# A change to a kernel

A Trainium2 kernel in Tile. Each change is traced through the code before it is run; then its result is given, and at the end why.

## The inputs

From the reference program:

~~~python
D_MODEL = 1024
BATCH = 1
SEQ = 512
DEPTH = 1
DEC_BATCH = 8
DEC_SEQ = 1
PAST_LEN = 2048
PAGE_SIZE = 128
N_HEADS = 16
HEAD_DIM = D_MODEL // N_HEADS
N_KV_HEADS = 4
GROUP = N_HEADS // N_KV_HEADS
KV_W = N_KV_HEADS * HEAD_DIM
D_CONV = D_MODEL
CONV_WIDTH = 31
D_FF = 4 * D_MODEL
CMP_STRIDE = 16
CMP_LEN = 2 * CMP_STRIDE
SLC_BLOCK = 64
SLC_RATIO = SLC_BLOCK // CMP_STRIDE
N_SEL = 16
WINDOW = 512
NSA_Q_BLOCK = 16
EPS = 1e-6
IN_SIZES = (2 * D_CONV, N_HEADS * HEAD_DIM) + (KV_W,) * 6 + (3 * N_HEADS, D_MODEL, D_MODEL)
IN_OFFSETS = tuple(int(v) for v in np.cumsum(IN_SIZES)[:-1])
D_IN = sum(IN_SIZES)
F32 = jnp.float32
kernel_name = "hybrid_conformer_nsa_decode_step"
~~~

The reference program's inputs, by name, type and shape:

~~~text
x_prompt: float32 [1, 512, 1024]
x_sample: float32 [8, 1, 1024]
cache_cmp_kv: float32 [1, 160, 128, 2, 4, 64]
cache_slc_kv: float32 [1, 160, 128, 2, 4, 64]
state_win_kv: float32 [1, 8, 512, 2, 4, 64]
state_conv: float32 [1, 8, 30, 1024]
page_table: int32 [8, 16]
ln1_g: float32 [1, 1024]
w_in: float32 [1, 1024, 6704]
cmp_pos: float32 [1, 32, 2, 64]
cmp_w: float32 [1, 32, 2]
cmp_w1: float32 [1, 2, 64, 64]
cmp_w2: float32 [1, 2, 64, 64]
conv_w: float32 [1, 31, 1024]
conv_b: float32 [1, 1024]
conv_ln_g: float32 [1, 1024]
conv_ln_b: float32 [1, 1024]
w_conv_pw: float32 [1, 1024, 1024]
w_out: float32 [1, 1024, 1024]
ln2_g: float32 [1, 1024]
w_up: float32 [1, 1024, 4096]
w_down: float32 [1, 4096, 1024]
lnf_g: float32 [1024]
~~~

## The kernel

This version passes the check below. Parts that the changes do not touch are left out, as marked.

~~~python
from contextlib import ExitStack, nullcontext
import numpy as np
import concourse.bass as bass
import concourse.tile as tile
from concourse import mybir
from concourse.bass import ds
from concourse._compat import with_exitstack
F32 = mybir.dt.float32
F32R = mybir.dt.float32r
I32 = mybir.dt.int32
AF = mybir.ActivationFunctionType
OP = mybir.AluOpType
AX = mybir.AxisListType
PSUM = bass.MemoryType.PSUM
P = 128
NP_ = 512
NB = 8
T = NP_ + NB
HT = T - 2 * P
HS = (slice(0, 2 * P), slice(2 * P, T))
D = 1024
KD = D // P
NH = 16
NKV = 4
HD = 64
CW = 31
FF = 4096
EPS = 1e-6
FILL = 3000
TL_S = True
SGX, KTS_B, SG_B, U1, Y1, UP1 = 3, 5, 4, 2, 4, 4
SC_D = (1, 2)
# ... lines 33 to 35 left out
PP_B, PT_B, BM_B = 4, 3, 1
SORDER = (8, 9, 0, 1, 2, 3, 4, 5, 6, 7)
LOW2 = "vector"
CG_B, QK_B = 4, 2
CONV_D = (0, 1, 2, 3, 4, 5, 6, 7)
CONV_S, W_V2 = (), 20
PT_A = (0, 1)
PRI_C, PRI_S, PRI_V, W_V = 2000, 500, 100, 56
GF_E = lambda nc: nc.gpsimd
PARTS = ((0, 4), (4, 6), (6, 8))
CA_D = (0, 1, 2, 3, 4, 5, 6, 7)
PRI_N, PO_B, TMP_B = 300, 2, 4
PRI_H, PRI_U, CV1 = 300, 100, 8
WR_B = 3
DUP_E = lambda nc: nc.scalar
PFIRST, ST_B, CS_B = True, 4, 7
U_AT, V_AT = 108, 121
U_EARLY = (20, 36, 44, 62)
POOL_P, PROJ_D = True, False
GA1, W_G, PRI_G = 1, 2, 500
W_P, W_D, W_S, W_D2, W_C, W_U = 55, 55, 120, 40, 300, 20
WIN_E = lambda nc: nc.gpsimd
XF = False
LOW_D = 6
P_AT = 5
SQ_D, WARM, EARLY = (), 20, 2
NORDER = "q0 q1 s02 m0 m1 t0 t1 r0 q2 q4 q3 s25 m4 m2 t4 m3 t2 t3"
PACK = 5000
GA_AT, GC_AT = (0, 1, 3, 5, 7, 8, 9, 10), (11, 12, 13, 14, 15, 16, 17, 18)
SYNC = mybir.DependencyInfo(mybir.DependencyClass.Sync, mybir.DependencyReason.DATA)
BIG = 1e30
FLOOR = 1e25
QS = -(HD ** -0.5)
SLOPES = np.power(np.float32(2.0), (-8.0 * np.arange(1, NH + 1, dtype=np.float32) / NH).astype(np.float32)).astype(np.float32)
C_U = 0
C_Q = 2048
C_KC, C_VC, C_KS, C_VS, C_KW, C_VW = (3072 + 256 * i for i in range(6))
C_NG = 4608
C_GC = 4656
C_GA = 5680
def shape_constants():
# ... lines 77 to 100 left out
    c["scb"] = np.tile(scb, (4, 1)).astype(f)
# ... lines 102 to 122 left out
def hybrid_layer(ctx: ExitStack, tc: tile.TileContext, I, C, O):
# ... lines 124 to 136 left out
    def f32(ap):
        return ap.bitcast(F32)
    def area(name, bufs=1, side="left"):
        st = ExitStack()
        return st, st.enter_context(tc.tile_pool(name=name, bufs=bufs, side=side, reuse_waits="tile"))
    consts = ctx.enter_context(tc.tile_pool(name="consts", bufs=1))
    keep_s, keep = area("keep")
    wt_s, wts = area("wts", bufs=2)
    tm_s, temps = area("temps", bufs=TMP_B)
    hp_s, hp = area("hp")
    ck_s, ckp = area("ck")
    plp_s, plp = area("plp")
    PS = {}
    def phase(key, name, bufs):
        st = ctx.enter_context(ExitStack())
        pool_ = st.enter_context(tc.tile_pool(name=name, bufs=1, space=PSUM, reuse_waits="tile"))
        for tag, n in bufs.items():
            PS[tag] = pool_, n
        PS[key] = st
    def pstile(shape, name, tag):
        pool_, n = PS[tag]
        return pool_.tile(shape, F32, name=name, tag=tag, bufs=n)
    def psd(name="psd"):
        return pstile([P, HT], name, "psd")
    def pss(shape, name="pss"):
        return pstile(shape, name, "pss")
    def pst(shape, name="pst"):
        return pstile(shape, name, "pst")
    def psj(shape, name="psj"):
        return pstile(shape, name, "psd" if PROJ_D else "pst")
    def psp(shape, name="psp"):
        return pstile(shape, name, "psp")
    def pso(shape, name="pso"):
        return pstile(shape, name, "pso")
    def psx(shape, name="psx"):
        return pstile(shape, name, "psx")
    def psn(shape=(P, HT), name="psn"):
        return pstile(list(shape), name, "psn" if "psn" in PS else "psd")
    def psy(shape, name="psy"):
        return pstile(shape, name, "psy")
    phase("d", "psd", {"psd": 2})
    phase("x", "ps1", PS1)
    def const(shape, name, dt=F32):
        return consts.tile(shape, dt, name=name)
    def hold(shape, name, dt=F32):
        return keep.tile(shape, dt, name=name)
    ini, init = area("init")
    def once(shape, name, dt=F32):
        return init.tile(shape, dt, name=name)
    def bcast(ap, n):
        return bass.AP(tensor=ap.tensor, offset=ap.offset, ap=[[0, P], [1, n]])
    def newton(r, v, tmp):
        dve.tensor_mul(tmp, r, r)
        dve.tensor_mul(tmp, tmp, v)
        dve.tensor_scalar(tmp, tmp, -0.5, 1.5, op0=OP.mult, op1=OP.add)
        dve.tensor_mul(r, r, tmp)
# ... lines 193 to 200 left out
    def xload(j):
        nc.sync.dma_start(xts[j] if j < 4 else xts[j][:NB], xp[P * j:P * j + P] if j < 4 else xs)
# ... lines 203 to 217 left out
    gic = ckp.tile([P, NB, 4, 2], I32, name="gic")
# ... lines 219 to 221 left out
    wpa = ckp.tile([P, 4, 2, 32], F32, name="wpa")
    wpb = ckp.tile([P, 2, P], F32, name="wpb")
# ... lines 224 to 226 left out
    w1bd = ckp.tile([P, 2, P], F32, name="w1bd")
    w2bd = ckp.tile([P, 2, P], F32, name="w2bd")
# ... lines 229 to 231 left out
    dist = plp.tile([P, 568], F32, name="dist")
# ... lines 233 to 238 left out
    def first_loads():
        nc.sync.dma_start(cwr, I["conv_w"][0])
        nc.sync.dma_start(wp, I["cmp_w"][0])
        for r in range(2):
            nc.sync.dma_start(pos2[:, :, r], I["cmp_pos"][0])
        for i, n in enumerate(("ln2_g", "conv_b", "conv_ln_g", "conv_ln_b")):
            nc.sync.dma_start(vr[8 * i:8 * i + 8], I[n][0].rearrange("(k p) -> k p", p=P))
    def small_loads():
        cw_ = I["cmp_w"]
        for s in range(2):
            nc.sync.dma_start(wq[:, s], bass.AP(tensor=cw_.tensor, offset=cw_.offset + 32 * s, ap=[[0, 32], [8, 4], [1, 8]]))
        nc.sync.dma_start(wqb, bass.AP(tensor=cw_.tensor, offset=cw_.offset + 32, ap=[[0, 8], [2, 16], [1, 2]]))
        for s in range(2):
            nc.sync.dma_start(w1bd[64 * s:64 * s + 64, :, 64 * s:64 * s + 64], I["cmp_w1"][0].rearrange("j d e -> d j e"))
            nc.sync.dma_start(w2bd[64 * s:64 * s + 64, :, 64 * s:64 * s + 64], I["cmp_w2"][0].rearrange("j e f -> e j f"))
        nc.sync.dma_start(dist, C["dist"])
# ... lines 255 to 278 left out
    def gather(cache, ix, g):
        return pool.indirect_dma_start(out=g.rearrange("p r f -> p (r f)"), out_offset=None, in_=cache,
                                in_offset=bass.IndirectOffsetOnAxis(ap=ix, axis=0))
    def norm1():
        def squares(j):
            n = P if j < 4 else NB
            if j in SQ_D:
                dve.scalar_tensor_tensor(sqs[0][:n], xts[j][:n], 1.0, xts[j][:n], op0=OP.mult, op1=OP.mult,
                                         accum_out=ss[:n, j:j + 1])
            else:
                act.activation(sqs[1][:n], xts[j][:n], AF.Square, accum_out=ss[:n, j:j + 1])
        def stats(c):
            dve.tensor_scalar(rs[:, 1, c], ss[:, c], 1.0 / D, EPS, op0=OP.mult, op1=OP.add)
            act.activation(rs[:, 0, c], rs[:, 1, c], AF.Sqrt)
            dve.reciprocal(rs[:, 0, c], rs[:, 0, c])
            newton(rs[:, 0, c], rs[:, 1, c], rs[:, 2, c])
        def scale(j):
            n = P if j < 4 else NB
            return dve.scalar_tensor_tensor(xts[j][:n], xts[j][:n], rs[:n, 0, j:j + 1], g1b[:n], op0=OP.mult, op1=OP.mult)
        def turn(j):
            n = P if j < 4 else NB
            for kk in range(2):
                ps = (pss if j % 2 else pst)([P, 4, P])
                for k in range(4):
                    c = (4 * kk + k) * P
                    pe.transpose(ps[:, k, :n], xts[j][:n, c:c + P], ident[:n, :n])
                oh = hH[:, 4 * kk:4 * kk + 4, P * j:P * j + n]
                act.copy(oh, ps[:, :, :n])
                last = dve.tensor_sub(hL[:, 4 * kk:4 * kk + 4, P * j:P * j + n], ps[:, :, :n], f32(oh))
            return last
        def rows():
            pt4 = pta.rearrange("p b (i a) -> p (b i) a", a=4)
            dve.tensor_tensor(pt4, pti.rearrange("p b (i a) -> p (b i) a", a=4), iof[:, None, 22:26].to_broadcast([P, 4 * NB, 4]),
                              op=OP.mult)
            dve.tensor_reduce(ptc.rearrange("p b i -> p (b i)"), pt4, axis=AX.X, op=OP.add)
            for rh in range(2):
                dve.tensor_scalar(gic[:, :, :, rh], ptc, 64.0, iof[:, 20 + rh:21 + rh], op0=OP.mult, op1=OP.add)
            pt2 = pta.rearrange("p (t u) a -> p t (u a)", u=2)
            dve.tensor_tensor(pt2, pti.rearrange("p (t u) a -> p t (u a)", u=2), iof[:, None, 26:58].to_broadcast([P, 4, 32]), op=OP.mult)
            dve.tensor_reduce(ptf[:, :4], pt2, axis=AX.X, op=OP.add)
            dve.tensor_scalar(gib, ptf[:, :4], 128.0, iof[:, 58:59], op0=OP.mult, op1=OP.add)
# ... lines 320 to 341 left out
    hH = hp.tile([P, KD, T], F32R, name="hH", tag="H")
    hL = hp.tile([P, KD, T], F32R, name="hL", tag="L")
    early, ends = {}, []
    LOW, loaded = [pool], []
    RAW = [wts, WR_B]
    def wfetch(w, pieces, r0=0, start=False):
        raws = []
        for h in range(2):
            if start:
                raw = once([P, KD // 2, P], f"wraw{pieces[0][0]}{h}")
            else:
                raw = RAW[0].tile([P, KD // 2, P], F32, name="wraw", tag="raw", bufs=RAW[1])
# ... lines 354 to 360 left out
    def wload(w, pieces, r0=0, low=None, ins=None):
        raws = early.pop(pieces[0][0], None) or wfetch(w, pieces, r0)
        o = sum(n for c, n in pieces)
        wh = wts.tile([P, KD, P], F32R, name="wh")
        wl = wts.tile([P, KD, P], F32R, name="wl")
        for h, raw in enumerate(raws):
            a, b = wh[:, KD // 2 * h:KD // 2 * h + KD // 2, :o], wl[:, KD // 2 * h:KD // 2 * h + KD // 2, :o]
            act.copy(a, raw[:, :, :o])
            with after(ins):
                lo = (low or (dve if 2 <= len(loaded) < LOW_D else LOW[0])).tensor_tensor(b, raw[:, :, :o], f32(a), op=OP.subtract)
            if ins and h == 0:
                tc.add_manual_dep(lo.ins, ins.ins.name, SYNC, reason="scaled")
        loaded.append(wh)
        return wh, wl
    def after(ins):
        return tc.issue_after(ins.ins) if ins else nullcontext()
    def packed(makers, *ready_):
        with tc.high_priority(offset=PACK):
            for n, make in enumerate(makers):
                mm = make()
                for i in ready_ if n == 0 else ():
                    tc.add_manual_dep(mm.ins, i.ins.name, SYNC, reason="packed")
        return mm
    def dense(wh, wl, aH, aL, evac, n=P, ins=None, halves=(0, 1)):
        for hf in halves:
            c = HS[hf]
            ps = psd()[:, :c.stop - c.start]
            for k in range(KD):
                with after(ins):
                    pe.matmul(ps[:n], wh[:, k, :n], aH[:, k, c], start=(k == 0), stop=False)
                pe.matmul(ps[:n], wh[:, k, :n], aL[:, k, c], start=False, stop=False)
                end = pe.matmul(ps[:n], wl[:, k, :n], aH[:, k, c], start=False, stop=(k == KD - 1))
            ends.append(end)
            evac(hf, c, ps)
    def pcols(hf):
        return 2 * P * hf, 2 * P
    Qz = hold([P, 2, NB, 32], "Qz")
    pool.memset(Qz, 0.0)
    KX = hold([P, 2, 16], "KX")
    news = hold([P, 2, 256], "news")
    gtok = ckp.tile([P, 4, 48], F32, name="gtok")
# ... lines 402 to 404 left out
    ckD = plp.tile([P, NKV, 32], F32, name="ckD")
    VcD = plp.tile([P, NKV, HD], F32, name="VcD")
    VcZ = plp.tile([P, 4, HD], F32, name="VcZ")
    pool.memset(VcZ, 0.0)
    compK = ckp.tile([P, 2, NB, P], F32, name="compK")
    compV = ckp.tile([P, NB, 256], F32, name="compV")
# ... lines 411 to 414 left out
    def temp(name):
        return temps.tile([P, T], F32, name=name, tag="temp")
    QC, KV, built = {}, {}, set()
    def cmp_kv(ap):
        kvc = attnT[:, 4:]
        kvs = ys[:, :4]
        wc = ap.tile([P, 32, 2], F32, name="wc")
# ... lines 422 to 424 left out
            def ev(hf, c, ps):
                p0, n = pcols(hf)
                act.copy(kvc[:, f, p0:p0 + n], ps[:, :n])
                if hf == 1:
                    dve.tensor_copy(kvs[:, f], ps[:, n:])
# ... lines 430 to 443 left out
        pa_ = ap.tile([P, 512], F32, name="pf", tag="a")
# ... lines 445 to 480 left out
        def ev(hf, c, ps):
            act.activation(ngT[:48, c], ps[:48], AF.Tanh, scale=0.5)
# ... lines 483 to 495 left out
    def project(g):
        while g > 1 and g - 2 not in built:
            yield
        t4 = qk("qkv")
# ... lines 500 to 504 left out
        def q_evac(t):
            def ev(hf, c, ps):
                j = 2 * g + t
                act.activation(qc[:, t, c], ps, AF.Copy, scale=qscale[:, j:j + 1])
                if hf == 1:
                    for s in range(2):
                        act.activation(Qz[64 * s_:64 * s_ + 64, half, :, 4 * g + 2 * t + s], ps[64 * s:64 * s + 64, 2 * P:], AF.Copy, scale=QS)
            return ev
# ... lines 513 to 545 left out
    def build_k(g, ap):
        kw = KV[g][0]
        ks = ap.tile([P, 32 + NP_], F32, name="ks", bufs=2)
        for e in range(2):
            a, o = slice(64 * e, 64 * e + 64), slice(64 - 64 * e, 128 - 64 * e)
            KR[g, e, e], KR[g, e, 1 - e] = kw[a], ks[a]
            if g > 0:
                DUP_E(nc).dma_start(ks[a, 32:], kw[o, 32:32 + NP_])
            else:
                (act.copy if e else dve.tensor_copy)(ks[a, 32:], kw[o, 32:32 + NP_])
        if g > 0:
            add_ck(g)
    def add_ck(g):
        for e in range(2):
            act.copy(KR[g, e, 1][:, :32], ckD[64 * e:64 * e + 64, g])
    def attend(g, ap):
        while g not in QC:
            yield
        if g == 0:
            build_k(0, ap)
            yield
        for pr in range(2):
# ... lines 568 to 575 left out
            cphs, cst = [], None
            def score(r, e, i, ps, bias, ph, st):
                v = dve.tensor_tensor_reduce(out=ph, in0=ps, in1=bias, scale=slope[e], scalar=FLOOR, op0=OP.add, op1=OP.min,
                                             accum_out=st[:, 0, e, i:i + 1])
                if r >= 0:
                    HV.append(v)
                act.activation(ph, ph, AF.Exp, scale=-1.0, bias=st[:, 0, e, i:i + 1], accum_out=st[:, 1, e, i:i + 1])
                last_read[e] = v
            def weights(r, st):
                sm, rr = st[:, 1], st[:, 2]
                c = 16 * (r + 1) + 4 * g + 2 * pr
                dve.tensor_scalar(sm, sm, 1e-30, None, op0=OP.max)
                dve.reciprocal(rr, sm)
                dve.tensor_mul(rr, rr, gtok[:, :, c:c + 2].rearrange("p t e -> p e t"))
                return rr
            for r in (0, 1, -1):
                if r < 0:
                    while "cmp" not in built:
                        yield
                if r == (1 if ride else -1):
                    cst = ap.tile([P, 3, 2, 4], F32, name="st", bufs=ST_B)
                    cphs = [ap.tile([P, 4, 32], F32, name="pc", bufs=2) for e in range(2)]
                if r >= 0:
                    phs = []
                    st = ap.tile([P, 3, 2, 4], F32, name="st", bufs=ST_B)
                    for e in range(2):
                        pp = ap.tile([P, 1280], F32, name="pp", bufs=PP_B)
                        phs.append([pp[:, 64 * i * (i + 1):64 * (i + 1) * (i + 2)] for i in range(4)])
                    x = 32 if r == 1 and ride else 0
                    for step in ((0, 1), (2,), (3,)):
                        pb = [pss([P, 512]) for e in range(2)]
                        mms, reads = [], []
                        for i in step:
                            nk, xi, o = P * (i + 1), x if i < 3 else 0, P + x if i == 1 else 0
                            for e in range(2):
                                ps = pb[e][:, o:o + xi + nk]
                                mms.append(lambda ps=ps, e=e, i=i, xi=xi, nk=nk: pe.matmul(
                                    ps, rq(e, i), KR[g, e, r][:, 32 - xi:32 + nk], start=True, stop=True))
                                reads.append((r, e, i, ps[:, xi:], dbase[:, 384 - P * i:512], phs[e][i], st))
                                if xi:
                                    reads.append((-1, e, i, ps[:, :32], dcmp[i], cphs[e][:, i], cst))
# ... lines 617 to 633 left out
                if pr == 1 and g + 1 < NKV:
                    while g + 1 not in KV:
                        yield
                    if r == 0:
                        build_k(g + 1, ap)
                while "gates" not in built:
                    yield
                if r < 0:
# ... lines 642 to 649 left out
                    pt = ap.tile([P, 512], F32, name="pt", bufs=PT_B)[:, :2 * P].rearrange("p (e q) -> p e q", e=2)
# ... lines 651 to 655 left out
                    continue
                rr = weights(r, st)
                for e in range(2):
                    for i in range(4):
# ... lines 660 to 664 left out
                for js in ((0,), (1,), (2, 3)):
                    pts, cps = [], []
                    for e in range(2):
# ... lines 668 to 674 left out
                        pt = ap.tile([P, 512], F32, name="pt", bufs=PT_B)
# ... lines 676 to 687 left out
    def pool_cache(pp):
        ps_ = psp if POOL_P else pst
        for b in range(NB):
            po = psp([P, 2, 256])
            if b % 2 == 0:
                bd = pp.tile([P, 1, 512], F32, name="bd")
                gather(cache_b, gib[:, b // 2:b // 2 + 1], bd)
            for rh in range(2):
                gs, gd = [], []
                for i in range(4):
                    g = pp.tile([P, 2, 512], F32, name="cg", bufs=CG_B)
                    gd.append(gather(cache_c, gic[:, b, i, rh:rh + 1], g))
                    gs.append(g)
                while len(ends) <= P_AT:
                    yield
                with after(ends[P_AT] if b + rh == 0 else None):
# ... lines 704 to 711 left out
            acc = pp.tile([P, 512], F32, name="acc", tag="a")
# ... lines 713 to 716 left out
            pl = pp.tile([P, 2, 256], F32, name="pl", tag="a")
# ... lines 718 to 720 left out
            for j in range(2):
                ps = ps_([P, 256])
                pe.matmul(ps, w1bd[:, j], pl[:, j], start=True, stop=True)
                hid = pp.tile([P, 256], F32, name="hidc", bufs=1)
# ... lines 725 to 737 left out
    def sample_cmp(bp, msk, oC):
        bt = lambda shape, name: bp.tile(shape, F32, name=name)
# ... lines 740 to 804 left out
    class Sample:
        def __init__(self, sp, gp, msk, oC):
            self.sp, self.gp, self.msk, self.oC = sp, gp, msk, oC
            t = lambda sh, n, p=sp: p.tile(sh, F32, name=n)
            self.acc = t([P, 2 * NB + 4, P], "sacc")
            self.st = t([P, 2, 2 * NB + 4], "sst")
            self.sn = t([32, 2, NB], "snew")
            for n, sh, p in (("sb_slc", [P, 4, P], gp), ("sb_win", [P, 4, P], gp), ("sels", [P, 97], sp)):
                setattr(self, n, p.tile(sh, F32, name=n, tag="bm", bufs=BM_B) if n == "sb_win" else t(sh, n, p))
                nc.sync.dma_start(getattr(self, n), C[n])
        def first(self):
            ps = psx([32, NB, 2])
            for b in range(NB):
                for h in range(2):
                    pe.matmul(ps[:, b], Qz[:, h, b], KX[:, h, b:b + 9:8], start=(h == 0), stop=(h == 1))
            dve.tensor_copy(self.sn.rearrange("p s b -> p b s"), ps)
            yield
        def rows(self):
            self.n = n = getattr(self, "n", SGX - 1) + 1
            if n % (SGX + SG_B) < SGX:
                return UY["sgx"].tile([P, 4, 512], F32, name="sg", tag="sgx", bufs=SGX)
            return self.gp.tile([P, 4, 512], F32, name="sg", bufs=SG_B)
        def cached(self, b, q):
            g = self.rows()
            gather(cache_s, gix[:, b, q:q + 1], g)
            return g
        def window(self, b):
            if UY["pre"]:
                return UY["pre"].pop(0)
            g = self.rows()
            WIN_E(nc).dma_start(g, state_win[b].rearrange("(p r) f -> p r f", r=4))
            return g
        def attend(self, col):
            sp, st = self.gp, self.st
            if col < NB:
                bias = sp.tile([P, 4, P], F32, name="bm", tag="bm", bufs=BM_B)
# ... lines 841 to 845 left out
            for e in range(2):
# ... lines 847 to 849 left out
                for i in range(2):
# ... lines 851 to 854 left out
                    for h in range(2):
                        kt = sp.tile([P, 512], F32, name="kts", tag="kts", bufs=KTS_B)
# ... lines 857 to 865 left out
                t = sp.tile([P, 512], F32, name="tq", tag="kts", bufs=KTS_B)
                dve.tensor_tensor_reduce(out=t, in0=pq, in1=bias.rearrange("p r k -> p (r k)"), scale=1.0,
                                         scalar=FLOOR, op0=OP.add, op1=OP.min, accum_out=st[:, 0, at:at + 1])
                act.activation(t, t, AF.Exp, scale=-1.0, bias=st[:, 0, at:at + 1], accum_out=st[:, 1, at:at + 1])
                for r in range(4):
                    pe.transpose(pq[:, P * r:P * r + P], t[:, P * r:P * r + P], ident)
# ... lines 872 to 878 left out
        def finish(self):
            st, sn = self.st, self.sn
            t = lambda sh, n: self.sp.tile(sh, F32, name=n)
            a8, aw = t([32, 2, NB, 8], "a8"), t([32, 2, NB, 2], "aw")
            for n in range(4):
                q = slice(32 * n, 32 * n + 32)
                for e in range(2):
                    dve.tensor_copy(a8[:, :, :, 4 * e + n], st[q, :, e:2 * NB:2])
                dve.tensor_copy(aw[:, :, n // 2::2, n % 2], st[q, :, 2 * NB:])
            dve.tensor_scalar(a8[:, 0, :, 4:], a8[:, 0, :, 4:], self.sels[:32, 96:], None, op0=OP.add)
            m, l, x = t([32, 2, NB], "sm"), t([32, 2, NB], "sl"), t([32, 12 * NB], "sx")
# ... lines 890 to 916 left out
            gt = lambda name, tag, bufs: self.gp.tile([P, 512], F32, name=name, tag=tag, bufs=bufs)
# ... lines 918 to 959 left out
    U, Y, GC = {}, {}, {}
    cdone = []
    def utile():
        return uy1.tile([P, 552], F32, name="u", bufs=U1)
    def ytile(k):
        p, n = (uy1, Y1) if k < Y1 else (UY["p"], KD - Y1)
        return p.tile([P, T], F32, name="y", bufs=n)
    def u_proj():
        for k in range(KD):
            while (k >= U1 and k - U1 not in cdone) or (k >= UP1 and "late" not in UY):
                yield
            at = U_EARLY[k] if k < UP1 else U_AT
            while len(HP) <= at:
                yield
            ins = HP[at] if at else None
# ... lines 975 to 980 left out
            pool.memset(u[:, :30], 0.0)
            def ev(hf, c, ps):
                act.activation(tb[:, c], ps, AF.Tanh, scale=0.5)
                dve.scalar_tensor_tensor(u[:, 30 + c.start:30 + c.stop], tb[:, c], 1.0, ah[:, c], op0=OP.add,
                                         op1=OP.mult)
            dense(wh, wl, hH, hL, ev, ins=ins)
            act.copy(uT30[:, k], u[:, 512:550])
            U[k] = u
            yield
    pend = []
    def chan_sum():
        while "acc" in UY and pend:
            acc = UY["acc"][:, :NP_]
            if "sum" in UY:
                dve.tensor_add(acc, acc, pend.pop()[:, :NP_])
            elif len(pend) > 1:
                dve.tensor_add(acc, pend.pop()[:, :NP_], pend.pop()[:, :NP_])
                UY["sum"] = True
            else:
                return
    def conv_taps(ks, share):
        prev = None
        for k in ks:
            while k not in U or (k >= UP1 and "late" not in UY):
                yield
            u = U[k]
            while k >= Y1 and "p" not in UY:
                yield
            y = Y[k] = ytile(k)
            yk = y[:, :NP_]
            if share:
                act.activation(yk, u[:, 0:NP_], AF.Identity, scale=cwT[:, k, 0:1], bias=cbv[:, k:k + 1])
            else:
                with after(HV[V_AT] if k == max(UP1, ks[0]) and V_AT else prev):
                    dve.tensor_scalar(yk, u[:, 0:NP_], cwT[:, k, 0:1], cbv[:, k:k + 1], op0=OP.mult, op1=OP.add)
            for w in range(1, CW):
                if share:
                    tm = temp("ctm")[:, :NP_]
                    act.activation(tm, u[:, w:w + NP_], AF.Copy, scale=cwT[:, k, w:w + 1])
                    pool.tensor_tensor(yk, yk, tm, op=OP.add)
                else:
                    prev = dve.scalar_tensor_tensor(yk, u[:, w:w + NP_], cwT[:, k, w:w + 1], yk, op0=OP.mult, op1=OP.add)
                if w % 4 == 0:
                    yield
            cdone.append(k)
            pend.append(y)
            chan_sum()
    def conv_state(pp):
        for a in range(2):
            sr = pp.tile([P, 2, 512], F32, name="sr", tag="cg", bufs=CG_B).rearrange("p a c -> p (a c)")[:120]
            last = nc.sync.dma_start(sr, state_conv[4 * a:4 * a + 4].rearrange("b w c -> (b w) c"))
            for kk in range(2):
                ps = (psp if POOL_P else pst)([P, 4, 4, 30])
                for k in range(4):
                    c = P * (4 * kk + k)
                    pe.transpose(ps[:, k].rearrange("p b w -> p (b w)"), sr[:, c:c + P], ident[:120, :120])
                tm = pp.tile([P, 512], F32, name="tm", tag="a")[:, :480].rearrange("p (k b w) -> p k b w", k=4, b=4)
                w = cwT[:, 4 * kk:4 * kk + 4, None, 0:30].to_broadcast([P, 4, 4, 30])
                dve.tensor_tensor(tm, ps, w, op=OP.mult)
                dve.tensor_reduce(ys[:, 4 * kk:4 * kk + 4, 4 * a:4 * a + 4], tm, axis=AX.X, op=OP.add)
            yield
        with tc.issue_after(last.ins):
            last = nc.sync.dma_start(o_conv_s[0, :, 0:29], state_conv[:, 1:30])
        return last
    def conv_sample():
        t = post("yst")[:, :KD * NB].rearrange("p (k b) -> p k b", k=KD)
        dve.tensor_tensor(t, uT30[:, :, 30:38], cwT[:, :, 30:31].to_broadcast([P, KD, NB]), op=OP.mult)
        dve.tensor_add(ys, ys, t)
        dve.tensor_tensor(ys, ys, cbv[:, :, None].to_broadcast([P, KD, NB]), op=OP.add)
        dve.tensor_reduce(UY["acc"][:, NP_:T], ys.rearrange("p k b -> p b k"), axis=AX.X, op=OP.add)
        for kk in range(2):
            ps = psn([38, 4, P])
            for k in range(4):
                pe.transpose(ps[:, k], uT30[:, 4 * kk + k], ident)
            ct = post("ct")[:38, :512]
            act.copy(ct, ps.rearrange("p k c -> p (k c)"))
            nc.sync.dma_start(o_conv_p[0, 0, :, 512 * kk:512 * kk + 512], ct[:30])
            nc.sync.dma_start(o_conv_s[0, :, 29, 512 * kk:512 * kk + 512], ct[30:38])
        yield
    def colmean(src, eps, out, psum_tile, acc):
        prev = src(0)
        for k in range(1, KD):
            dve.tensor_add(acc, prev, src(k))
            prev = acc
        for hf in range(2):
            ps = psum_tile([P, HT])[:, :HS[hf].stop - HS[hf].start]
            pe.matmul(ps, ones, acc[:, HS[hf]], start=True, stop=True)
            dve.tensor_scalar(out[:, HS[hf]], ps, eps, None, op0=OP.add)
    def square(src, t):
        act.activation(t, src, AF.Square)
        return t
    def post(name):
        return UY["p"].tile([P, T], F32, name=name, tag="post", bufs=PO_B)
    def conv_norm():
        acc = UY["acc"]
        mean, rstd = (utile()[:, :T] for _ in range(2))
        for k in range(KD):
            pool.tensor_copy(Y[k][:, NP_:T], ys[:, k])
        for hf in range(2):
            ps = psn()[:, :HS[hf].stop - HS[hf].start]
            pe.matmul(ps, ones, acc[:, HS[hf]], start=True, stop=True)
            act.copy(mean[:, HS[hf]], ps)
        yield
        prev = None
        for k in range(KD):
            z = Y[k][:, :T]
            dve.tensor_sub(z, z, mean)
            sq = square(z, post("ysq"))
            if prev is not None:
                dve.tensor_add(acc, prev, sq)
                sq = acc
            prev = sq
            if k % 2:
                yield
        v5 = UY["v5"]
        ps = psn()
        for j in range(5):
            n = P if j < 4 else NB
            pe.matmul(ps[:n, j:j + 1], acc[:, P * j:P * j + n], ones[:, :1], start=True, stop=True)
        dve.memset(v5[:, 0], 1.0)
        dve.tensor_scalar(v5[:, 0, :4], ps[:, :4], EPS, None, op0=OP.add)
        dve.tensor_scalar(v5[:NB, 0, 4:], ps[:NB, 4:5], EPS, None, op0=OP.add)
        act.activation(v5[:, 1], v5[:, 0], AF.Sqrt)
        dve.reciprocal(v5[:, 1], v5[:, 1])
        newton(v5[:, 1], v5[:, 0], v5[:, 2])
        dg = acc[:, :512].rearrange("p (j t) -> p j t", j=4)
        for j in range(4):
            dve.tensor_scalar(dg[:, j], ident, v5[:, 1, j:j + 1], float(D), op0=OP.mult, op1=OP.mult)
        dve.tensor_scalar(acc[:, 512:], ident[:, :NB], v5[:, 1, 4:5], float(D), op0=OP.mult, op1=OP.mult)
        for hf in range(2):
            ps = psn()[:, :HS[hf].stop - HS[hf].start]
            pe.matmul(ps, ones, acc[:, HS[hf]], start=True, stop=True)
            act.copy(rstd[:, HS[hf]], ps)
        UY["rstd"] = rstd
        yield
    def conv_act():
        for k in range(KD):
            z = Y[k][:, :T]
            dve.tensor_mul(z, z, UY["rstd"])
            th, v = post("th"), post("v")
            act.activation(th, z, AF.Tanh, scale=half_ln[:, k:k + 1], bias=half_ln[:, 8 + k:9 + k])
            if k in CA_D:
                dve.tensor_scalar(v, z, half_ln[:, k:k + 1], half_ln[:, 8 + k:9 + k], op0=OP.mult, op1=OP.add)
            else:
                act.activation(v, z, AF.Identity, scale=half_ln[:, k:k + 1], bias=half_ln[:, 8 + k:9 + k])
            dve.scalar_tensor_tensor(z, th, 1.0, v, op0=OP.add, op1=OP.mult)
            yield
    def conv_split(cH, cL):
        for k in range(KD):
            z = Y[k][:, :T]
            act.copy(cH[:, k], z)
            dve.tensor_sub(cL[:, k], z, f32(cH[:, k]))
    def gate_attn():
        for k in range(KD):
            while ("attn", k) not in built or (k >= GA1 and ("scored", GA_AT[k]) not in UY):
                yield
            wh, wl = wload(w_in, [(C_GA + P * k, P)])
            ga = temp("ga")
            def ev(hf, c, ps):
                act.activation(ga[:, c], ps, AF.Tanh, scale=0.5)
                p0, n = pcols(hf)
                a = attnT[:, k, p0:p0 + n]
                dve.scalar_tensor_tensor(a, ga[:, p0:p0 + n], 1.0, a, op0=OP.add, op1=OP.mult)
            dense(wh, wl, hH, hL, ev, ins=UY["scored", GA_AT[k]] if k >= GA1 else None)
            dve.tensor_scalar(sA[:, k], ga[:, NP_:], 1.0, None, op0=OP.add)
            yield
    def gate_conv():
        for k in range(KD):
            while ("scored", GC_AT[k]) not in UY:
                yield
            wh, wl = wload(w_in, [(C_GC + P * k, P)])
            gc = GC[k] = gcp.tile([P, T], F32, name="gc", bufs=KD)
            dense(wh, wl, hH, hL, lambda hf, c, ps: act.activation(gc[:, c], ps, AF.Tanh, scale=0.5),
                  ins=UY["scored", GC_AT[k]])
            yield
    def merge(cH, cL, mH, mL):
        for k in range(KD):
            gc = GC[k]
            wh, wl = wload(w_pw, [(P * k, P)])
            def ev(hf, c, ps):
                g = gc[:, c]
                dve.scalar_tensor_tensor(g, g, 1.0, ps, op0=OP.add, op1=OP.mult)
                dve.tensor_add(g, attnT[:, k, c], g)
                act.activation(mH[:, k, c], g, AF.Copy, scale=0.5)
                dve.scalar_tensor_tensor(mL[:, k, c], g, 0.5, f32(mH[:, k, c]), op0=OP.mult, op1=OP.subtract)
            dense(wh, wl, cH, cL, ev)
            yield
    def run(*gens, until=None):
        gens = [e if len(e) == 3 else [e[0], e[1], 0.0] for e in gens]
        while gens and (until is None or any(e[0] is until for e in gens)):
            e = min(gens, key=lambda e: (e[2] + 0.5) / e[1])
            try:
                next(e[0])
                e[2] += 1
            except StopIteration:
                gens.remove(e)
        return [(e[0], e[1]) for e in gens]
    def seq(*gens):
        for g in gens:
            yield from g
    def urgent(g, n):
        while True:
            h = tc.high_priority(offset=n) if n else nullcontext()
            with h:
                try:
                    next(g)
                except StopIteration:
                    return
            yield
    def alternate(a, n, b, m):
        live = [(a, n), (b, m)]
        while live:
            for e in list(live):
                for _ in range(e[1]):
                    try:
                        next(e[0])
                    except StopIteration:
                        live.remove(e)
                        break
                    yield
    class low_priority:
        def __enter__(self):
            self.g = tc.high_priority(offset=-FILL)
            self.g.__enter__()
        def __exit__(self, *a):
            self.g.__exit__(*a)
    def filler(g):
        while True:
            with low_priority():
                try:
                    next(g)
                except StopIteration:
                    return
            yield
    early[C_Q] = wfetch(w_in, [(C_Q, P)])
    if not XF:
        early[C_Q + P] = wfetch(w_in, [(C_Q + P, P)], start=True)
    for j in range(2, 4):
        xload(j)
    if XF:
        early[C_Q + P] = wfetch(w_in, [(C_Q + P, P)], start=True)
    nc.sync.dma_start(pti.rearrange("p b a -> p (b a)"), bcast(I["page_table"], 16 * NB))
    nc.sync.dma_start(ix, C["ix"])
    first_loads()
    for a, b in ((C_KS, C_KW), (C_VS, C_VW))[:EARLY]:
        early[a] = wfetch(w_in, [(a, 64), (b, 64)])
    with tc.manual_schedule():
        last = norm1()
    ready = [wload(w_in, [(C_Q + P * t, P)], ins=scaled[1]) for t in range(2)]
    small_loads()
    small_prep()
    ini.close()
    def after_start(g):
        while True:
            with tc.issue_after(last.ins):
                try:
                    next(g)
                except StopIteration:
                    return
            yield
    qk_s, qkp = area("qkp")
    def qk(name):
        return qkp.tile([P, 3 * T + 32 + NP_], F32, name=name, tag="qk", bufs=QK_B)
    pa, ap = area("ap")
    uy1_s, uy1 = area("uy1", side="right")
    pl2_s, plp2 = area("plp2", side="right")
    UY = {}
    def project_all():
        if PFIRST:
            yield from project(0)
            yield from ngates()
        yield from cmp_kv(plp2)
        if not PFIRST:
            yield from ngates()
            yield from project(0)
        for g in range(1, NKV):
            yield from project(g)
    def pool_conv():
        yield from pool_cache(plp2)
        last = UY["cs"]
        for b in range(NB):
            with tc.issue_after(last.ins):
                last = nc.sync.dma_start(o_win_s[0, b, 0:511].rearrange("l j h d -> l (j h d)"), state_win[b, 1:512])
            yield
        pl2_s.close()
        while NKV - 1 not in KV:
            yield
        UY["mo"], mo = area("mo", side="right")
        UY["msk"], UY["oC"] = mo.tile([P, NB, 32], F32, name="msk"), mo.tile([P, 2, 256], F32, name="oC")
        sgx_s, UY["sgx"] = area("sgx", side="right")
        UY["sgx_s"], UY["pre"] = sgx_s, []
        for b in range(SGX):
            g = UY["sgx"].tile([P, 4, 512], F32, name="sg", tag="sgx", bufs=SGX)
            WIN_E(nc).dma_start(g, state_win[b].rearrange("(p r) f -> p r f", r=4))
            UY["pre"].append(g)
        cs, cp_ = area("cmpp", side="right")
        yield from urgent(sample_cmp(cp_, UY["msk"], UY["oC"]), PRI_C)
        cs.close()
    def lowered(g, n):
        while True:
            with tc.high_priority(offset=-n):
                try:
                    next(g)
                except StopIteration:
                    return
            yield
    heads = urgent(seq(*[attend(g, ap) for g in range(NKV)]), PRI_H) if PRI_H else seq(*[attend(g, ap) for g in range(NKV)])
    convs = lowered(conv_taps(CONV_D, False), PRI_V) if PRI_V else conv_taps(CONV_D, False)
    pooling = after_start(pool_conv())
    def gates():
        yield from gate_attn()
        while "late" not in UY:
            yield
        yield from gate_conv()
    ga_ = lowered(gates(), PRI_G) if PRI_G else gates()
    left = run((heads, 4 * (1 + 2 * 28)), (project_all(), W_D), (pooling, W_P), (lowered(u_proj(), PRI_U) if PRI_U else u_proj(), W_U), (convs, W_V),
               (conv_taps(CONV_S, True), W_V2), (ga_, W_G), until=heads)
    left = run(*left, until=pooling)
    UY["late"] = True
    pa.close()
    qk_s.close()
    plp_s.close()
    UY["st"], UY["p"] = area("uy", side="right")
    PS["x"].close()
    phase("x", "ps2", PS2)
    LOW[0] = getattr(nc, LOW2)
    gc_s, gcp = area("gcp", side="right")
    ss_, sp = area("sp", side="right")
    ck_s.close()
    sg_s, sgp = area("sgp")
    S = Sample(sp, sgp, UY["msk"], UY["oC"])
    cs2 = []
    def sample_stage():
        yield from urgent(S.first(), PRI_C)
        for col in SORDER:
            yield from urgent(S.attend(col), PRI_S)
    def conv_post():
        UY["acc"] = UY["p"].tile([P, T], F32, name="cacc")
        UY["v5"] = UY["p"].tile([P, 3, 5], F32, name="v5")
        chan_sum()
        while len(U) < KD:
            yield
        yield from conv_sample()
        while len(cdone) < KD:
            yield
        yield from conv_norm()
        yield from conv_act()
        while len(GC) < KD:
            yield
        cs2.extend(hp.tile([P, KD, T], F32R, name=n, tag=n[1]) for n in ("cH", "cL"))
        conv_split(*cs2)
    batches, post_ = sample_stage(), urgent(conv_post(), PRI_N)
    left = run((batches, W_S), *[(g, W_D2 if g is ga_ else w) for g, w in left], (post_, W_C), until=batches)
    left = run((urgent(S.finish(), PRI_C), 1), *left)
    cH, cL = cs2
    dve.tensor_mul(attnT[:, :, NP_:], attnT[:, :, NP_:], sA)
    sg_s.close()
    ss_.close()
    xs_, x1p = area("x1")
    x1 = x1p.tile([P, KD, T], F32, name="x1")
    w3s, w3 = area("w3")
    RAW[:] = w3, 4
    PS["x"].close()
    PS["d"].close()
    phase("x", "ps3", PS3)
    m2s, m2 = area("m2")
    mH = m2.tile([P, KD, T], F32R, name="mH")
    mL = m2.tile([P, KD, T], F32R, name="mL")
    def residual():
        for j in range(5):
            n = P if j < 4 else NB
            xt = UY["sgx"].tile([P, 4, 512], F32, name="xr", tag="sgx", bufs=SGX).rearrange("p r f -> p (r f)")[:, :D]
            nc.sync.dma_start(xt[:n], xp[P * j:P * j + P] if j < 4 else xs)
            for kk in range(2):
                ps = pst([P, 4, P])
                for k in range(4):
                    c = (4 * kk + k) * P
                    pe.transpose(ps[:, k, :n], xt[:n, c:c + P], ident[:n, :n])
                act.copy(x1[:, 4 * kk:4 * kk + 4, P * j:P * j + n], ps[:, :, :n])
            yield
    run((merge(cH, cL, mH, mL), 8), (residual(), 4))
    gc_s.close()
    UY["st"].close()
    UY["sgx_s"].close()
    UY["mo"].close()
    uy1_s.close()
    xgH = hp.tile([P, KD, T], F32R, name="xgH", tag="H")
    xgL = hp.tile([P, KD, T], F32R, name="xgL", tag="L")
    for k in range(KD):
        wh, wl = wload(w_out, [(P * k, P)])
        def ev(hf, c, ps):
            dve.tensor_add(x1[:, k, c], x1[:, k, c], ps)
        dense(wh, wl, mH, mL, ev)
        act.activation(xgH[:, k], x1[:, k], AF.Copy, scale=g2v[:, k:k + 1])
        dve.scalar_tensor_tensor(xgL[:, k], x1[:, k], g2v[:, k:k + 1], f32(xgH[:, k]), op0=OP.mult, op1=OP.subtract)
    ms, xacc = temp("ms"), temp("xacc")
    colmean(lambda k: square(x1[:, k], temp("xsq")), EPS, ms, pst, xacc)
    m2s.close()
    es, ep = area("ep")
    yt = attnT.rearrange("p k t -> p (k t)")[:, :4 * D].rearrange("p (j c) -> p j c", j=4)
    y8 = ep.tile([NB, D], F32, name="y8")
    gfb = ep.tile([P, D], F32, name="gfb")
    nc.sync.dma_start(gfb, bass.AP(tensor=I["lnf_g"].tensor, offset=I["lnf_g"].offset, ap=[[0, P], [1, D]]))
    fv = ep.tile([P, 3, 5], F32, name="fv")
    dve.memset(fv, 1.0)
    act.activation(fv[:, 2], fv[:, 1], AF.Sqrt)
    fe = ep.tile([P, 2, 5], F32, name="fe")
    dve.memset(fe, 1.0)
    ps = pst([P, 5])
    for j in range(5):
        n = P if j < 4 else NB
        pe.matmul(ps[:n, j:j + 1], xacc[:, P * j:P * j + n], ones[:, :1], start=True, stop=True)
    dve.tensor_scalar(fe[:, 0, :4], ps[:, :4], EPS, None, op0=OP.add)
    dve.tensor_scalar(fe[:NB, 0, 4:], ps[:NB, 4:5], EPS, None, op0=OP.add)
    dve.scalar_tensor_tensor(fe[:, 1], fe[:, 0], EPS, fe[:, 0], op0=OP.mult, op1=OP.mult)
    for k in range(KD):
        dve.tensor_mul(x1[:, k], x1[:, k], ms)
    as_, apool = area("at")
    aT = {}
    def up(hc):
        a = aT[hc] = apool.tile([P, 2, 4, T], F32R, name="aT", bufs=3)
        for k in range(4):
            wh, wl = wload(w_up, [(512 * hc + P * k, P)], low=dve)
            def ev(hf, c, ps):
                rl = temp("rl")[:, c]
                act.activation(rl, ps, AF.Relu)
                act.activation(a[:, 0, k, c], rl, AF.Square)
                dve.tensor_mul(rl, rl, rl)
                dve.tensor_sub(a[:, 1, k, c], rl, f32(a[:, 0, k, c]))
            dense(wh, wl, xgH, xgL, ev)
    def down(q):
        a0, a1 = aT[2 * q], aT[2 * q + 1]
        class cat:
            def __init__(self, l):
                self.l = l
            def __getitem__(self, ix):
                p, k, c = ix
                return (a0, a1)[k // 4][p, self.l, k % 4, c]
        for hs, k in [((0, 1), k) for k in range(KD)] if q < 3 else [((hf,), k) for hf in range(2) for k in range(KD)]:
            wh, wl = wload(w_down, [(P * k, P)], r0=D * q, low=dve)
            def ev(hf, c, ps):
                dve.tensor_add(x1[:, k, c], x1[:, k, c], ps)
            dense(wh, wl, cat(0), cat(1), ev, halves=hs)
            if q == 3:
                tokens(hs[0], k)
                if k == KD - 1:
                    final(hs[0])
    held = {}
    def tokens(hf, k):
        js = range(2 * hf, 2 * hf + 2)
        ps = pst([P, 2, P])
        for j in js:
            pe.transpose(ps[:, j - 2 * hf], x1[:, k, P * j:P * j + P], ident)
        act.copy(yt[:, 2 * hf:2 * hf + 2, P * k:P * k + P], ps)
        p = next(i for i, (a, b) in enumerate(PARTS) if a <= k < b)
        a, b = PARTS[p]
        if hf == 1:
            if k == a:
                held[p] = pst([NB, 4, P])
            pe.transpose(held[p][:, k - a], x1[:, k, NP_:], ident)
        if k < b - 1:
            return
        c = slice(P * a, P * b)
        if hf == 1:
            act.copy(y8[:, c], held[p][:, :b - a].rearrange("p k c -> p (k c)"))
        for j in range(2 * hf, 2 * hf + 2 + hf):
            y, n = (yt[:, j, c], P) if j < 4 else (y8[:, c], NB)
            if j % 2:
                dve.scalar_tensor_tensor(temp("sqd")[:n, :P * (b - a)], y, 1.0, y, op0=OP.mult, op1=OP.mult,
                                         accum_out=fv[:n, p, j:j + 1])
            else:
                act.activation(temp("sqa")[:n, :P * (b - a)], y, AF.Square, accum_out=fv[:n, p, j:j + 1])
            if p < 2:
                GF_E(nc).tensor_tensor(y, y, gfb[:n, c], op=OP.mult)
    def final(hf):
        js = slice(2 * hf, 2 * hf + 2 + hf)
        f0, f1, f2 = (fv[:, i, js] for i in range(3))
        c = slice(P * PARTS[2][0], D)
        dve.tensor_add(f0, f0, f1)
        dve.tensor_add(f0, f0, f2)
        dve.scalar_tensor_tensor(f1, f0, 1.0 / D, fe[:, 1, js], op0=OP.mult, op1=OP.add)
        act.activation(f0, f1, AF.Sqrt)
        dve.reciprocal(f0, f0)
        newton(f0, f1, f2)
        for j in range(js.start, js.stop):
            y, n = (yt[:, j], P) if j < 4 else (y8, NB)
            r = fv[:n, 0, j:j + 1]
            if j % 2:
                act.activation(y[:, :c.start], y[:, :c.start], AF.Copy, scale=r)
            else:
                dve.tensor_scalar(y[:, :c.start], y[:, :c.start], r, None, op0=OP.mult)
            dve.scalar_tensor_tensor(y[:, c], y[:, c], r, gfb[:n, c], op0=OP.mult, op1=OP.mult)
            nc.sync.dma_start(o_yp[0, P * j:P * j + P] if j < 4 else o_ys.rearrange("b s d -> (b s) d"), y)
    up(0)
    up(1)
    for q in range(4):
        if q < 3:
            up(2 * q + 2)
        down(q)
        if q < 3:
            up(2 * q + 3)
    as_.close()
    for st in (es, w3s, xs_, hp_s, tm_s, wt_s, keep_s, PS["x"]):
        st.close()
_INS = ["x_prompt", "x_sample", "cache_cmp_kv", "cache_slc_kv", "state_win_kv", "state_conv", "page_table", "ln1_g", "w_in",
        "cmp_pos", "cmp_w", "cmp_w1", "cmp_w2", "conv_w", "conv_b", "conv_ln_g", "conv_ln_b", "w_conv_pw", "w_out",
        "ln2_g", "w_up", "w_down", "lnf_g"]
_OUTS = [(1, 512, 1024), (8, 1, 1024), (1, 1, 512, 2, 4, 64), (1, 8, 1, 2, 4, 64), (1, 1, 512, 2, 4, 64),
         (1, 8, 1, 2, 4, 64), (1, 1, 512, 2, 4, 64), (1, 8, 512, 2, 4, 64), (1, 1, 30, 1024), (1, 8, 30, 1024)]
def kernel(**inputs):
    import concourse.bacc as bacc
    from concourse.bass_utils import run_bass_kernel_spmd
    nc = bacc.Bacc("TRN2", target_bir_lowering=False, num_devices=1, dynamic_dma_scratch_size=8192)
    arrays, I, C, O = {}, {}, {}, []
    for name in _INS:
        a = np.ascontiguousarray(inputs[name])
        arrays[f"in_{name}_dram"] = a
        I[name] = nc.dram_tensor(f"in_{name}_dram", a.shape, mybir.dt.from_np(a.dtype), kind="ExternalInput").ap()
    for name, a in shape_constants().items():
        arrays[f"c_{name}_dram"] = a
        C[name] = nc.dram_tensor(f"c_{name}_dram", a.shape, F32, kind="ExternalInput").ap()
    for i, shape in enumerate(_OUTS):
        O.append(nc.dram_tensor(f"out_{i}_dram", shape, F32, kind="ExternalOutput").ap())
    with tile.TileContext(nc, schedule_with_timeline_sim=TL_S) as tc:
        hybrid_layer(tc, I, C, O)
    r = run_bass_kernel_spmd(nc, [arrays], core_ids=[0])
    return tuple(r.results[0][f"out_{i}_dram"] for i in range(len(_OUTS)))
~~~

## The check

Each version is built for the chip and then run in the instruction-level simulator with its race detector on. The run must end, and the outputs must be finite and agree with the reference within bounds. A version can fail by a data race, a semaphore race, a deadlock, NaN or inf, wrong values, a read of memory that it has not written, or a refusal by the build. The simulator fills memory that was never written with NaN and refuses most reads of bytes that still belong to an earlier tile. Tile gives a tile its slot at its first write; tiles of one tag take their slots in the order in which the code first writes them, while other ready work may be reordered; a deadlock over slots is found when the kernel is built.

## Change 1, to the kernel above

~~~diff
--- before.py
+++ after.py
@@ -1130,6 +1130,7 @@
             z = Y[k][:, :T]
             act.copy(cH[:, k], z)
             dve.tensor_sub(cL[:, k], z, f32(cH[:, k]))
+            yield
     def gate_attn():
         for k in range(KD):
             while ("attn", k) not in built or (k >= GA1 and ("scored", GA_AT[k]) not in UY):
@@ -1309,7 +1310,6 @@
     ck_s.close()
     sg_s, sgp = area("sgp")
     S = Sample(sp, sgp, UY["msk"], UY["oC"])
-    cs2 = []
     def sample_stage():
         yield from urgent(S.first(), PRI_C)
         for col in SORDER:
@@ -1325,14 +1325,9 @@
             yield
         yield from conv_norm()
         yield from conv_act()
-        while len(GC) < KD:
-            yield
-        cs2.extend(hp.tile([P, KD, T], F32R, name=n, tag=n[1]) for n in ("cH", "cL"))
-        conv_split(*cs2)
     batches, post_ = sample_stage(), urgent(conv_post(), PRI_N)
     left = run((batches, W_S), *[(g, W_D2 if g is ga_ else w) for g, w in left], (post_, W_C), until=batches)
     left = run((urgent(S.finish(), PRI_C), 1), *left)
-    cH, cL = cs2
     dve.tensor_mul(attnT[:, :, NP_:], attnT[:, :, NP_:], sA)
     sg_s.close()
     ss_.close()
@@ -1344,8 +1339,11 @@
     PS["d"].close()
     phase("x", "ps3", PS3)
     m2s, m2 = area("m2")
-    mH = m2.tile([P, KD, T], F32R, name="mH")
-    mL = m2.tile([P, KD, T], F32R, name="mL")
+    cH = m2.tile([P, KD, T], F32R, name="cH", tag="H")
+    cL = m2.tile([P, KD, T], F32R, name="cL", tag="L")
+    run((urgent(conv_split(cH, cL), PRI_N), 1))
+    mH = hp.tile([P, KD, T], F32R, name="mH", tag="H")
+    mL = hp.tile([P, KD, T], F32R, name="mL", tag="L")
     def residual():
         for j in range(5):
             n = P if j < 4 else NB
@@ -1364,8 +1362,8 @@
     UY["sgx_s"].close()
     UY["mo"].close()
     uy1_s.close()
-    xgH = hp.tile([P, KD, T], F32R, name="xgH", tag="H")
-    xgL = hp.tile([P, KD, T], F32R, name="xgL", tag="L")
+    xgH = m2.tile([P, KD, T], F32R, name="xgH", tag="H")
+    xgL = m2.tile([P, KD, T], F32R, name="xgL", tag="L")
     for k in range(KD):
         wh, wl = wload(w_out, [(P * k, P)])
         def ev(hf, c, ps):
@@ -1375,7 +1373,6 @@
         dve.scalar_tensor_tensor(xgL[:, k], x1[:, k], g2v[:, k:k + 1], f32(xgH[:, k]), op0=OP.mult, op1=OP.subtract)
     ms, xacc = temp("ms"), temp("xacc")
     colmean(lambda k: square(x1[:, k], temp("xsq")), EPS, ms, pst, xacc)
-    m2s.close()
     es, ep = area("ep")
     yt = attnT.rearrange("p k t -> p (k t)")[:, :4 * D].rearrange("p (j c) -> p j c", j=4)
     y8 = ep.tile([NB, D], F32, name="y8")
@@ -1398,7 +1395,7 @@
     as_, apool = area("at")
     aT = {}
     def up(hc):
-        a = aT[hc] = apool.tile([P, 2, 4, T], F32R, name="aT", bufs=3)
+        a = aT[hc] = (hp, hp, apool)[hc % 3].tile([P, 2, 4, T], F32R, name="aT", tag="HLa"[hc % 3])
         for k in range(4):
             wh, wl = wload(w_up, [(512 * hc + P * k, P)], low=dve)
             def ev(hf, c, ps):
@@ -1480,7 +1477,7 @@
         if q < 3:
             up(2 * q + 3)
     as_.close()
-    for st in (es, w3s, xs_, hp_s, tm_s, wt_s, keep_s, PS["x"]):
+    for st in (es, m2s, w3s, xs_, hp_s, tm_s, wt_s, keep_s, PS["x"]):
         st.close()
 _INS = ["x_prompt", "x_sample", "cache_cmp_kv", "cache_slc_kv", "state_win_kv", "state_conv", "page_table", "ln1_g", "w_in",
         "cmp_pos", "cmp_w", "cmp_w1", "cmp_w2", "conv_w", "conv_b", "conv_ln_g", "conv_ln_b", "w_conv_pw", "w_out",
~~~

### Trace

1. The diff, hunk by hunk.
   - `conv_split`: a `yield` after each k, so it becomes a generator.
   - `cs2 = []` is removed.
   - `conv_post`: the wait `while len(GC) < KD`, the hp tiles cH/cL and the call of `conv_split` are removed.
   - `cH, cL = cs2` is removed.
   - After `m2s, m2 = area("m2")`: cH/cL go to m2 tags "H"/"L", `conv_split` is run there, and mH/mL go to hp tags "H"/"L".
   - xgH/xgL move from hp to m2, tags "H"/"L".
   - `m2s.close()` before `area("ep")` is removed.
   - `up`: aT comes from `(hp, hp, apool)[hc % 3]` with tag `"HLa"[hc % 3]` and no `bufs=3`.
   - The closing list gains m2s between es and w3s.
   No semaphore is written by hand and no PSUM tag changes.

2. Does the generator really execute? The new call is `run((urgent(conv_split(cH, cL), PRI_N), 1))`. Its one argument is a 2-tuple (generator, 1), and `run` extends it to [g, 1, 0.0]. `until` is None, so the loop continues until StopIteration. `urgent` calls `next(g)` under the priority context: trip 1 writes cH[:,0] and cL[:,0], trip 4 writes k=3, trip 8 writes k=7, and the ninth `next` ends it. All 8 columns are written before `merge` is traced. Under a plain call nothing would run, but no plain call remains in the printed code.

3. Are Y[0..7] complete and still allocated when `conv_split` reads them? `run((urgent(S.finish(), PRI_C), 1), *left)` has no `until`, so post_ and the gates are exhausted there, `conv_act` included. Its last write to z is `dve.scalar_tensor_tensor(z, th, 1.0, v, ...)`. Y lives in uy1 (k<4) and UY["p"] (k≥4). These close at `uy1_s.close()` and `UY["st"].close()`, after merge. Between them, residual uses tag "sgx" in another pool. The data is alive, and the read-after-write dependency on z is tracked.

4. What did the removed wait on GC protect? It kept the first write of cH, which shared hp tag "H" with hH, behind the trace of the last hH reader in `gate_conv`. Now the first new tenant of hp "H" is mH, written in `merge`'s `act.activation(mH[:, k, c], ...)`. By then `left` is empty, so all eight `gate_conv` trips have traced their `dense(wh, wl, hH, hL, ...)`. The remaining use of GC, `gc = GC[k]` in merge, also comes after that exhaustion. The suspicion closes on the `run(..., *left)` line. Parts of u_proj, cmp_kv, ngates and project are left out, but they are generators exhausted in the earlier `run` calls.

5. Single-slot tags: hp and m2 are opened by `area(name)` with `bufs=1`. The order in hp "H" is hH, mH, aT[0], aT[3], aT[6]; in hp "L" it is hL, mL, aT[1], aT[4], aT[7]. In m2 "H" it is cH, xgH, and "L" likewise; apool "a" holds aT[2], aT[5]. The question is whether any tile is read after its successor's first write in the code.
   - cH is read by merge's `dense(wh, wl, cH, cL, ev)`, all eight k, before the w_out loop writes xgH[:,0].
   - mH is read by the w_out `dense(wh, wl, mH, mL, ev)`, all before `up(0)`.
   - xgH is read by every `up` through `up(7)`; nothing succeeds it in m2.

6. aT by hand. The calls run up0, up1, up2, down0, up3, up4, down1, up5, up6, down2, up7, down3. up3 takes H after aT[0] was read in down0. up4 takes L after aT[1] was read in down0. up5 takes "a" after aT[2] was read in down1. up6 takes H after aT[3] was read in down1. up7 takes L after aT[4] was read in down2. down3 reads aT[6] in H and aT[7] in L, both live together. No tile is displaced before its last read.

7. Could slots deadlock? The first `ev` of up(0) claims a temp "rl" and then needs hp "H", which is released by the w_out matmuls on mH. The matmul before that `ev` reads xgH[:, 0..7]. xgH[:,7] is derived from x1[:,7], written by the evacuation of the last w_out group, so the mH matmuls for that half are already ahead; the other half is needed likewise by the k=7 activation over full T. No w_out work waits on "rl". For up3, the needed release is by down0, whose `wh`, `raw` and psd first writes precede up3's in the same tags. Its evacuation `dve.tensor_add(x1[:, k, c], ...)` takes no temp. No cycle results.

8. Could xgH's new slot wait on itself? xgH[:,0] needs cH released by merge; merge needs hp "H" from hH and x1 is not read by it. mH needs cH matmuls only. The chain is hH → mH → w_out → aT[0], and cH → xgH; it is acyclic.

9. Space. One [P, KD, T] tile is 8·520·4 = 16640 B per partition, and aT [P, 2, 4, T] is also 16640 B, so mixing them in a tag does not grow it. In merge: two in hp and two in m2, as before. In the up phase, before: hp 33280 and at 3·16640 = 49920. After: hp 33280, m2 33280 and at 16640, the same 83200 B. ep adds the same to both. At the opening of ep alone there are 33280 B more than before, but that is below the later peak with apool, and the right-side areas have been closed.

10. Nesting and addresses. The left areas open as x1, w3, m2, ep, at. ep and at no longer overlay m2, so xgH is not overlaid by ep.

11. Operands and indices. `act.copy(cH[:, k], z)` and the DVE subtraction are SBUF to SBUF, legal for both engines; z and cH both start at partition 0, so the Trainium skill's warning about two SBUF inputs in different quadrants is not met. cL reads `f32(cH[:, k])` on DVE after ACT writes it; Tile tracks that pair. `cat` indexes `[p, l, k % 4, c]`, and aT's shape is unchanged. Neither cH nor aT touches PSUM. The conv_split instructions have raised priority, but priority does not remove their dependencies on Y or on the reused addresses.

12. Remaining names: `cs2` has no printed reader left, and mH/mL, cH/cL are bound before the merge call. The riskiest access is mH's first write over hH in hp "H". It is closed by the exhausting `run((urgent(S.finish(), PRI_C), 1), *left)` plus the tag's slot release. No fault is left standing; the forecast is that the version passes, with values unchanged because only placement and trace order moved.

Verdict before the run: it passes the check (chance of passing: 90 in 100).

### Result

The version passed the check.

## Why change 1 passed

A near version was refused by the build:

~~~text
ValueError: Not enough space for pool "c2" with 32.5 kb per partition, max_allocated=0 in MemoryType.SB. There was 2 kb per partition left
  Pool allocated at kernel.py:141
  line 1505, in kernel: hybrid_layer(tc, I, C, O)
~~~

From that version to this one:

~~~diff
--- before.py
+++ after.py
@@ -1340,10 +1340,9 @@
     phase("x", "ps3", PS3)
     m2s, m2 = area("m2")
-    mH = m2.tile([P, KD, T], F32R, name="mH")
-    mL = m2.tile([P, KD, T], F32R, name="mL")
-    c2s, c2 = area("c2")
-    cH = c2.tile([P, KD, T], F32R, name="cH")
-    cL = c2.tile([P, KD, T], F32R, name="cL")
+    cH = m2.tile([P, KD, T], F32R, name="cH", tag="H")
+    cL = m2.tile([P, KD, T], F32R, name="cL", tag="L")
     run((urgent(conv_split(cH, cL), PRI_N), 1))
+    mH = hp.tile([P, KD, T], F32R, name="mH", tag="H")
+    mL = hp.tile([P, KD, T], F32R, name="mL", tag="L")
     def residual():
         for j in range(5):
@@ -1359,5 +1358,4 @@
             yield
     run((merge(cH, cL, mH, mL), 8), (residual(), 4))
-    c2s.close()
     gc_s.close()
     UY["st"].close()
@@ -1365,6 +1363,6 @@
     UY["mo"].close()
     uy1_s.close()
-    xgH = hp.tile([P, KD, T], F32R, name="xgH", tag="H")
-    xgL = hp.tile([P, KD, T], F32R, name="xgL", tag="L")
+    xgH = m2.tile([P, KD, T], F32R, name="xgH", tag="H")
+    xgL = m2.tile([P, KD, T], F32R, name="xgL", tag="L")
     for k in range(KD):
         wh, wl = wload(w_out, [(P * k, P)])
@@ -1376,5 +1374,4 @@
     ms, xacc = temp("ms"), temp("xacc")
     colmean(lambda k: square(x1[:, k], temp("xsq")), EPS, ms, pst, xacc)
-    m2s.close()
     es, ep = area("ep")
     yt = attnT.rearrange("p k t -> p (k t)")[:, :4 * D].rearrange("p (j c) -> p j c", j=4)
@@ -1399,5 +1396,5 @@
     aT = {}
     def up(hc):
-        a = aT[hc] = apool.tile([P, 2, 4, T], F32R, name="aT", bufs=3)
+        a = aT[hc] = (hp, hp, apool)[hc % 3].tile([P, 2, 4, T], F32R, name="aT", tag="HLa"[hc % 3])
         for k in range(4):
             wh, wl = wload(w_up, [(512 * hc + P * k, P)], low=dve)
@@ -1481,5 +1478,5 @@
             up(2 * q + 3)
     as_.close()
-    for st in (es, w3s, xs_, hp_s, tm_s, wt_s, keep_s, PS["x"]):
+    for st in (es, m2s, w3s, xs_, hp_s, tm_s, wt_s, keep_s, PS["x"]):
         st.close()
 _INS = ["x_prompt", "x_sample", "cache_cmp_kv", "cache_slc_kv", "state_win_kv", "state_conv", "page_table", "ln1_g", "w_in",
~~~

The easiest place to break was the first write of mH over hH in hp tag "H" (mL over hL in "L"), because the removed `while len(GC) < KD` no longer orders gate work before it. `left = run((urgent(S.finish(), PRI_C), 1), *left)` has no `until`, so it runs every remaining generator to its end. All printed `dense(wh, wl, hH, hL, ...)` calls are therefore traced before `merge` writes mH, and Tile's slot wait orders that write after them.

The near version shows the price of not reusing those slots. It kept mH/mL in m2 and asked for a further pool "c2" of two [P, KD, T] tiles. Each is 8·520·4 = 16640 B, so two make 33280 B = 32.5 kb, the message's number, with only 2 kb left. Meanwhile hp still held the space of hH/hL, which nothing printed reads any longer. The new lines put cH/cL in m2 and mH/mL in hp, so two pairs suffice during `merge`.

The later moves keep each pair alive: xgH/xgL follow cH/cL in m2 while mH/mL are still read, and aT then follows mH/mL in hp. The deciding rules come from the code (one slot per tag) and the message (space).

The trace in hindsight. The forecast was right. Steps 4, 5 and 9 decided it: generators exhausted before mH, tags handed on after the last read, and equal space (83200 B before and after in the up phase, recounted). Step 8 is false in "mH needs cH matmuls only": merge's evacuation also reads `gc[:, c]` and `attnT[:, k, c]`, and mH needs hH's release, which the same step's chain includes. Its acyclic conclusion stands, since those are produced by work traced earlier. Step 4 leans on partly left-out u_proj, cmp_kv, ngates and project, and says so. Step 10's statement that ep and at no longer overlay m2 is inferred from the order in which the areas open and close, as no addresses are printed. The result settles the doubts about slot deadlock and space; hardware timing is not run.

To carry over. When tiles swap between single-slot pools to save space, check that each tag's former tenant has its last reader traced before the successor's first write, and count the pairs that the open pools hold, those no longer read included, against the space.
